# A change to a kernel

A Trainium2 kernel in raw Bass. Each change is traced through the code before it is run; then its result is given, and at the end why.

## The inputs

From the reference program:

~~~python
D_MODEL = 1024
BATCH = 1
SEQ = 2048
DEPTH = 2
DEC_BATCH = 1
DEC_SEQ = 64
PAST_LEN = 2048
CHUNK = 64
N_A_LAYERS = DEPTH // 2
N_B_LAYERS = DEPTH - N_A_LAYERS
D_RNN = D_MODEL
GATE_BLOCK = 256
N_GATE_BLOCKS = D_RNN // GATE_BLOCK
CONV_W = 4
LRU_C = 8.0
HEAD_DIM = 64
N_HEADS = D_MODEL // HEAD_DIM
N_KV = 2
GROUP = N_HEADS // N_KV
WINDOW = 128
WIN_CHUNKS = WINDOW // CHUNK
EPS = 1e-6
NEG = -1e30
kernel_name = "yoco_rglru_swa_sink_stream_step"
_drawn_inputs = setup_inputs
def setup_inputs(seed: int = 0) -> dict:
    key = jax.random.key(seed)
    ks = jax.random.split(key, 32)
    f32 = jnp.float32
    nrm = lambda k, shape, scale: jax.random.normal(k, shape, f32) * scale
    u = jax.random.uniform(ks[14], (N_A_LAYERS, D_RNN), f32, 0.9, 0.999)
    return {
        "x_prompt": nrm(ks[0], (BATCH, SEQ, D_MODEL), 1.0),
        "x_sample": nrm(ks[1], (DEC_BATCH, DEC_SEQ, D_MODEL), 1.0),
        "state_conv": nrm(ks[2], (N_A_LAYERS, DEC_BATCH, CONV_W - 1, D_RNN), 1.0),
        "state_rglru": nrm(ks[3], (N_A_LAYERS, DEC_BATCH, D_RNN), 0.5),
        "cache_k_win": nrm(ks[4], (DEC_BATCH, WINDOW, N_KV, HEAD_DIM), 1.0),
        "cache_v_win": nrm(ks[5], (DEC_BATCH, WINDOW, N_KV, HEAD_DIM), 1.0),
        "norm_a": 1.0 + nrm(ks[6], (N_A_LAYERS, D_MODEL), 0.02),
        "w_in_a": nrm(ks[7], (N_A_LAYERS, D_MODEL, 2 * D_RNN), D_MODEL ** -0.5),
        "conv_w": nrm(ks[8], (N_A_LAYERS, CONV_W, D_RNN), CONV_W ** -0.5),
        "conv_b": nrm(ks[9], (N_A_LAYERS, D_RNN), 0.02),
        "w_gate_x": nrm(ks[10], (N_A_LAYERS, N_GATE_BLOCKS, GATE_BLOCK, GATE_BLOCK), GATE_BLOCK ** -0.5),
        "b_gate_x": nrm(ks[11], (N_A_LAYERS, D_RNN), 0.02),
        "w_gate_a": nrm(ks[12], (N_A_LAYERS, N_GATE_BLOCKS, GATE_BLOCK, GATE_BLOCK), GATE_BLOCK ** -0.5),
        "b_gate_a": nrm(ks[13], (N_A_LAYERS, D_RNN), 0.02),
        "lru_lambda": jnp.log(u) - jnp.log1p(-u),
        "w_out_a": nrm(ks[15], (N_A_LAYERS, D_RNN, D_MODEL), D_RNN ** -0.5),
        "norm_kv": 1.0 + nrm(ks[16], (D_MODEL,), 0.02),
        "w_kv": nrm(ks[17], (D_MODEL, 2 * N_KV * HEAD_DIM), D_MODEL ** -0.5),
        "k_norm": 1.0 + nrm(ks[18], (HEAD_DIM,), 0.02),
        "norm_b": 1.0 + nrm(ks[19], (N_B_LAYERS, D_MODEL), 0.02),
        "w_in_b": nrm(ks[20], (N_B_LAYERS, D_MODEL, 2 * N_HEADS * HEAD_DIM), D_MODEL ** -0.5),
        "q_norm": 1.0 + nrm(ks[21], (N_B_LAYERS, HEAD_DIM), 0.02),
        "sinks": nrm(ks[22], (N_B_LAYERS, N_HEADS), 0.5),
        "w_out_b": nrm(ks[23], (N_B_LAYERS, N_HEADS * HEAD_DIM, D_MODEL), (N_HEADS * HEAD_DIM) ** -0.5),
    }
def setup_inputs(seed=0):
    import zlib
    import numpy as np
    out = dict(_drawn_inputs(seed))
    spreads = {}
    factors = {'b_gate_x': 7.186,
     'b_gate_a': 8.0,
     'norm_kv': 2.853,
     'k_norm': 2.835,
     'norm_b': 8.0,
     'q_norm': 8.0,
     'sinks': 8.0}
    for name, (base, spread) in spreads.items():
        noise = np.random.default_rng([zlib.crc32(name.encode()), seed]).standard_normal(out[name].shape)
        drawn = base * np.exp(spread * noise) if base else spread * noise
        out[name] = __import__('jax').numpy.asarray(drawn.astype(out[name].dtype))
    for name, factor in factors.items():
        out[name] = (out[name] * factor).astype(out[name].dtype)
    return out
~~~

## The kernel

This version passes the check below. Parts that the changes do not touch are left out, as marked.

~~~python
from contextlib import ExitStack
import concourse.bass as bass
from concourse import mybir
from concourse.alu_op_type import AluOpType as ALU
F32 = mybir.dt.float32
F32R = mybir.dt.float32r
ACT = mybir.ActivationFunctionType
AX = mybir.AxisListType
P = 128
D = 1024
NB = D // P
SAMPLE = 64
PROMPT = 2048
TOTAL = SAMPLE + PROMPT
WINDOW = 128
# ... lines 16 to 20 left out
PT = 352
PN = TOTAL // PT
RT = 264
RN = TOTAL // RT
AT = 256
# ... lines 26 to 38 left out
def need(eng, sem, value):
    if isinstance(value, int) and value <= 0:
        return
    eng.wait_ge(sem, value)
# ... lines 43 to 50 left out
def known(s, low, high):
    return low <= s <= high if isinstance(s, int) else True
def cols(start, n):
    return bass.ds(start, n)
def build(nc, A):
    stack = ExitStack()
    with stack:
# ... lines 58 to 61 left out
        def tensors(where):
            def sb(name, shape, dt=F32):
                return where.enter_context(nc.sbuf_tensor(name, shape, dt))
# ... lines 65 to 111 left out
        def project_memory(tag, heads):
            with ExitStack() as own:
                b = tensors(own)
                m = Parts()
                m.tag, m.heads = tag, heads
                m.banks = [bank[(0 if heads else 4) + i] for i in range(4)]
                m.sum_bank = bank[4 if heads else 0]
                m.extra = (b(f"{tag}_w_hi", [P, SLOTS_C, D], F32R), b(f"{tag}_w_lo", [P, SLOTS_C, D], F32R))
                m.x = b(f"{tag}_x", [P, 4 if heads else NB, PT])
                m.hi = [b(f"{tag}_hi{i}", [P, NB, PT], F32R) for i in range(2)]
                m.lo = [b(f"{tag}_lo{i}", [P, NB, PT], F32R) for i in range(2)]
                m.sq = b(f"{tag}_sq", [P, 1, PT])
                m.acc = b(f"{tag}_acc", [P, 1, PT])
                m.std = b(f"{tag}_std", [P, PT])
                m.out = b(f"{tag}_out", [P, 4, PT])
                if not heads:
                    m.xb = b(f"{tag}_xb", [P, 2, PT + 2 * HALO])
                if heads:
                    m.q = b(f"{tag}_q", [P, 4, PT])
                    m.q2 = b(f"{tag}_q2", [P, 2, PT])
                    m.qstd = b(f"{tag}_qstd", [P, PT])
            m.x_hi = sem(f"{tag}_x_hi")
            m.x_lo = sem(f"{tag}_x_lo")
            m.sq_done = sem(f"{tag}_sq_done")
            m.sq_added = sem(f"{tag}_sq_added")
# ... lines 137 to 147 left out
            if not heads:
                m.halo_read, m.conv_step, m.conv_done = sem(f"{tag}_halo_read"), sem(f"{tag}_conv_step"), sem(f"{tag}_conv_done")
                m.halo_set = sem(f"{tag}_halo_set")
            m.x_loaded = sems(f"{tag}_x_loaded", m.x.shape[1])
            m.stored = sems(f"{tag}_stored", m.out.shape[1])
# ... lines 153 to 155 left out
        a1.source, a1.dst, a1.unit, a1.gain, a1.phase = A["xT"], (A["xc"], A["sga"]), U_A1, G_A, 0
        with ExitStack() as own:
# ... lines 158 to 172 left out
            r.sq = b("r_sq", [P, 2, RT])
# ... lines 174 to 187 left out
        r.m2_done = sem("r_m2_done")
        r.ix_done = sem("r_ix_done")
        r.mult_done = sem("r_mult_done")
        r.bx_done = sem("r_bx_done")
        r.scan_done = sem("r_scan_done")
        r.h_kept = sem("r_h_kept")
        r.y_done = sem("r_y_done")
        r.y_high = sem("r_y_high")
        r.y_low = sem("r_y_low")
        r.out_done = sem("r_out_done")
        r.resid_done = sem("r_resid_done")
        r.x1_high = sem("r_x1_high")
        r.x1_low = sem("r_x1_low")
        r.sq_done = sem("r_sq_done")
        r.sq_added = sem("r_sq_added")
        r.kv_mm = sem("r_kv_mm")
        r.ms_done = sem("r_ms_done")
        r.std_done = sem("r_std_done")
        r.rstd_done = sem("r_rstd_done")
        r.kv_read = sem("r_kv_read")
        r.k2_done = sem("r_k2_done")
        r.kms_done = sem("r_kms_done")
        r.kstd_done = sem("r_kstd_done")
        r.krec_done = sem("r_krec_done")
        r.k_done = sem("r_k_done")
        r.v_stored = sem("r_v_stored")
        r.k_stored = sem("r_k_stored")
        b1 = project_memory("b1", True)
        b1.first_weights, b1.next_units = False, 8
        b1.source, b1.dst, b1.unit, b1.gain, b1.phase = A["x1"], (A["qn"], A["sgb"]), U_B1, G_B, 2
        mid.close()
        with ExitStack() as own:
            b = tensors(own)
            m = Parts()
            m.q = [b(f"m_q{i}", [P, AT // CHUNK, NB, CHUNK]) for i in range(2)]
            m.sg = [b(f"m_sg{i}", [P, NB, AT]) for i in range(2)]
            m.k = [b(f"m_k{i}", [P, 2, WINDOW + AT]) for i in range(2)]
            m.vt = [b(f"m_vt{i}", [P, WINDOW + AT]) for i in range(2)]
            m.v = [b(f"m_v{i}", [P, 5, P]) for i in range(2)]
            m.y_hi = [b(f"m_y_hi{i}", [P, NB, AT + SAMPLE], F32R) for i in range(2)]
            m.y_lo = [b(f"m_y_lo{i}", [P, NB, AT + SAMPLE], F32R) for i in range(2)]
            m.p = b("m_p", [P, 2, 4, 192])
            m.pt_a = b("m_pt_a", [P, 512])
            m.pt_b = b("m_pt_b", [P, 512])
            m.y = b("m_y", [P, 2, 4, CHUNK])
            m.xres = b("m_xres", [P, 2, AT + SAMPLE])
            m.out = b("m_out", [P, 2, AT + SAMPLE])
            m.nmax = b("m_nmax", [P, 2, 4])
            m.nm = b("m_nm", [P, 2, 4])
            m.sm = b("m_sm", [P, 2, 4])
            m.es = b("m_es", [P, 2, 4])
            m.den = b("m_den", [P, 2, 4])
            m.dsum = b("m_dsum", [P, 2, 4])
            m.rden = b("m_rden", [P, 2, 4])
        m.tile_loaded = sems("m_tile_loaded", 2)
        m.xres_loaded, m.stored = sems("m_xres_loaded", 2), sems("m_stored", 2)
        m.k_scaled = sem("m_k_scaled")
        m.s_done = sem("m_s_done")
        m.max_done = sem("m_max_done")
        m.nm_done = sem("m_nm_done")
        m.sm_done = sem("m_sm_done")
        m.exp_done = sem("m_exp_done")
        m.es_done = sem("m_es_done")
        m.dsum_done = sem("m_dsum_done")
        m.rden_done = sem("m_rden_done")
        m.p_done = sem("m_p_done")
        m.t_done = sem("m_t_done")
        m.pta_done = sem("m_pta_done")
        m.ptb_done = sem("m_ptb_done")
        m.pv_done = sem("m_pv_done")
        m.y_done = sem("m_y_done")
        m.y_high = sem("m_y_high")
        m.y_low = sem("m_y_low")
        m.vt_done = sem("m_vt_done")
        m.va_done = sem("m_va_done")
        m.vb_done = sem("m_vb_done")
        m.out_done = sem("m_out_done")
        m.added = sem("m_added")
        m.p_zero = sem("m_p_zero")
        m.v_zero = sem("m_v_zero")
# ... lines 268 to 279 stand in the diff
                        t = s - 1
                        if j >= NB:
                            eng.wait_ge(m.silu_done, NB * t + j - NB + 1)
                        elif m.heads:
                            eng.wait_ge(m.q_normed, NB * t + j + 1)
# ... lines 285 to 307 stand in the diff
                    eng.wait_ge(m.ms_done, t + 1)
                    need(eng, m.evacuated, 2 * NB * t)
                    nc.scalar.activation(m.std[:, :], m.sum_bank[:, 0:PT], ACT.Sqrt, scale=1.0 / D,
                                         bias=eps[:, 0:1]).then_inc(m.std_done, 1)
                for j in range(2 * NB):
                    if known(s, 1, PN):
                        if m.heads and j < NB:
                            eng.wait_ge(m.evacuated, 2 * NB * t + j + 1)
# ... lines 316 to 321 stand in the diff
                            need(eng, m.q_normed, NB * t + q)
                            nc.scalar.activation(m.qstd[:, :], bank[5 + q % 2][:, 0:PT], ACT.Sqrt,
# ... lines 324 to 334 stand in the diff
            eng.wait_ge(const_loaded, 16 * N_CONST)
            eng.wait_ge(const_made, 3)
            need(eng, phase_end, m.phase)
            run_steps(eng, 2, PN, PN + 1, body)
        LW_TERMS = 8
        LW_STEPS = 5 + 2 * LW_TERMS + 4
        def decays(eng):
            eng.wait_ge(lw_act, 2)
            steps = [0]
            def step(op):
                steps[0] += 1
                op.then_inc(lw_step, 1)
                eng.wait_ge(lw_step, steps[0])
            e, z, z2, acc, tmp = (lw[:, k, :] for k in (1, 2, 3, 4, 5))
            step(nc.vector.tensor_scalar(tmp, e, 2.0, None, ALU.add))
            step(nc.vector.reciprocal(tmp, tmp))
            step(nc.vector.tensor_tensor(z, e, tmp, ALU.mult))
            step(nc.vector.tensor_tensor(z2, z, z, ALU.mult))
            step(nc.vector.memset(acc, 1.0 / (2 * LW_TERMS + 1)))
            for k in range(LW_TERMS - 1, -1, -1):
                step(nc.vector.tensor_tensor(acc, acc, z2, ALU.mult))
                step(nc.vector.tensor_scalar(acc, acc, 1.0 / (2 * k + 1), None, ALU.add))
            step(nc.vector.tensor_tensor(acc, acc, z, ALU.mult))
            step(nc.vector.tensor_scalar(tmp, vec[:, LAM, :], -1.0, 0.0, ALU.mult, ALU.max))
            step(nc.vector.scalar_tensor_tensor(out=tmp, in0=acc, scalar=2.0, in1=tmp, op0=ALU.mult, op1=ALU.add))
# ... lines 360 to 366 stand in the diff
                nc.vector.scalar_tensor_tensor(out=m.lo[par][:, blk, :], in0=m.x[:, blk % nx, :],
                                               scalar=vec[:, m.gain, blk:blk + 1], in1=m.hi[par][:, blk, :].bitcast(F32),
                                               op0=ALU.mult, op1=ALU.subtract).then_inc(m.x_lo, 1)
                eng.wait_ge(m.sq_done, n + 1)
                if blk == 0:
                    need(eng, m.ms_done, s)
                    nc.vector.tensor_copy(m.acc[:, 0, :], m.sq[:, 0, :]).then_inc(m.sq_added, 1)
                else:
                    eng.wait_ge(m.sq_added, n)
                    nc.vector.tensor_tensor(m.acc[:, 0, :], m.acc[:, 0, :], m.sq[:, 0, :], ALU.add)\
                      .then_inc(m.sq_added, 1)
            def norm_head(t, q):
# ... lines 379 to 386 stand in the diff
                if blk is not None:
                    input_block(s, par, blk)
                if m.first_weights and isinstance(s, int) and s == PN and j == NB:
                    decays(eng)
                unit = project_unit(m, s, j)
                if unit and unit[0] < VECTOR_UNITS:
                    low_part(eng, nc.vector, unit[0])
            def body(s, par):
                t = s - 1
                if known(s, 1, PN):
                    eng.wait_ge(m.std_done, t + 1)
                    nc.vector.reciprocal(m.std[:, :], m.std[:, :]).then_inc(m.rstd_done, 1)
                for j in range(2 * NB):
# ... lines 400 to 408 stand in the diff
                            branch(s, t, j)
                            continue_input(s, par, j)
                            continue
                        if m.heads and j < NB:
# ... lines 413 to 419 stand in the diff
                n, q = NB * t + j, j % 2
                first = isinstance(t, int) and t == 0
                parts = ((0, 0, SAMPLE), (SAMPLE + HALO, SAMPLE, PT - SAMPLE)) if first else ((0, 0, PT),)
                need(eng, m.conv_done, n - 1)
                for w0, o, width in parts:
                    op = nc.vector.tensor_tensor(m.xb[:, q, w0 + HALO:w0 + HALO + width], m.banks[j % 4][:, o:o + width],
                                                 m.std[:, o:o + width], ALU.mult)
                op.then_inc(m.evacuated, 1)
                need(eng, m.halo_set, n - NB + 1)
                nc.vector.tensor_copy(m.xb[:, q, 0:HALO], halo[:, j, :]).then_inc(m.halo_read, 1)
                if first:
                    nc.vector.memset(m.xb[:, q, HALO + SAMPLE:2 * HALO + SAMPLE], 0.0).then_inc(m.halo_read, 1)
                    eng.wait_ge(m.halo_read, 2 * (j + 1))
# ... lines 433 to 446 stand in the diff
                        else:
                            op = nc.vector.scalar_tensor_tensor(out=out, in0=x, scalar=vec[:, CW + tap, j:j + 1],
                                                                in1=out, op0=ALU.mult, op1=ALU.add)
                        if tap < CONV - 1:
                            op.then_inc(m.conv_step, 1)
                op.then_inc(m.conv_done, 1)
                if first:
                    nc.vector.tensor_copy(halo_sample[:, j, :], m.xb[:, q, SAMPLE:SAMPLE + HALO])
                    end = PT + HALO
                else:
                    end = PT
                nc.vector.tensor_copy(halo[:, j, :], m.xb[:, q, end:end + HALO]).then_inc(m.halo_set, 1)
            need(eng, phase_end, m.phase)
            run_steps(eng, 2, PN, PN + 1, body)
        def project_tensor(eng, m):
            def head_sum(t, q):
                eng.wait_ge(m.q2_done, NB * t + q + 1)
                need(eng, m.qstd_done, NB * t + q - 1)
                nc.tensor.matmul(bank[5 + q % 2][:, 0:PT], head_ones[:, :], m.q2[:, q % 2, :], start=True, stop=True)\
                  .then_inc(m.qms_done, 1)
            def body(s, par):
                if not known(s, 1, PN):
                    return
                t, tp = s - 1, 1 - par
                for j in range(2 * NB):
                    eng.wait_ge(w_split, m.unit + j + 1)
                    need(eng, m.evacuated, 2 * NB * t + j - 3)
                    w = slot(j, m.extra)
                    for n, (kt, (pw, px)) in enumerate((kt, q) for kt in range(NB) for q in three):
                        if j == 0 and n % 3 == 0:
                            eng.wait_ge(m.x_lo, NB * t + kt + 1)
                        x = (m.hi, m.lo)[px][tp]
                        mm = nc.tensor.matmul(m.banks[j % 4][:, 0:PT], w[pw][:, kt * P:(kt + 1) * P], x[:, kt, :],
                                              start=(n == 0), stop=(n == 3 * NB - 1))
                    mm.then_inc(m.proj_done, 1)
                    if j == 0:
                        eng.wait_ge(m.sq_added, NB * (t + 1))
                        need(eng, m.std_done, t)
                        nc.tensor.matmul(m.sum_bank[:, 0:PT], ones[:, :], m.acc[:, 0, :], start=True, stop=True)\
                          .then_inc(m.ms_done, 1)
                    if m.heads and 2 <= j < NB + 2:
                        head_sum(t, j - 2)
            eng.wait_ge(const_made, 5)
            eng.wait_ge(const_pool, 2)
            need(eng, phase_end, m.phase)
            run_steps(eng, 2, PN, PN + 1, body)
        VECTOR_UNITS = 4
        def load_unit(eng, u):
            need(eng, w_split, u - 1)
            eng.dma_start(raw[:, u % 2, :], A["weights"][u, :, :]).then_inc(raw_loaded[u % 2], 16)
        def slot_of(u):
            if u < U_GATE:
                return slot(u - U_A1, a1.extra)
            if u < U_B1:
                return slot(u - U_GATE)
            return slot(u - U_B1, b1.extra) if u < U_OUT_B else slot(u - U_OUT_B)
        def high_part(eng, u, freed=None, count=0):
            eng.wait_ge(raw_loaded[u % 2], 16 * (u // 2 + 1))
            if freed is not None:
                eng.wait_ge(freed, count)
            nc.scalar.activation(slot_of(u)[0], raw[:, u % 2, :], ACT.Copy).then_inc(w_high, 1)
        def low_part(eng, ops, u):
            high, low = slot_of(u)
            eng.wait_ge(w_high, u + 1)
            ops.tensor_tensor(low, raw[:, u % 2, :], high.bitcast(F32), ALU.subtract).then_inc(w_split, 1)
        def low_units(eng, first, end):
            for u in range(first, end):
                if u >= VECTOR_UNITS:
# ... lines 515 to 520 stand in the diff
        def project_unit(m, s, j):
            if not isinstance(s, int):
                return None
            if m.first_weights and s == 0 and j in (0, 2, 4, 6, 8):
                return (m.unit + j // 2,)
            if m.first_weights and s == 1 and j + 5 < 2 * NB:
                return (m.unit + 5 + j,)
            if not m.first_weights and s == 0 and j >= SLOTS_A + SLOTS_B:
                return (m.unit + j,)
            if s == PN and 1 <= j <= m.next_units:
                k = j - 1
                return m.unit + 2 * NB + k, m.proj_done, 2 * NB * (PN - 1) + k + 1
            return None
        def recurrent_units(s, g):
            places = {(RN, 0): 0, (RN, 1): 2, (RN, 3): 4, (RN + 1, 0): 6, (RN + 1, 1): 8, (RN + 1, 2): 10,
                      (RN + 1, 3): 12}
            if not isinstance(s, int) or (s, g) not in places:
                return []
            out = []
            for k in (places[s, g], places[s, g] + 1):
                if k < UNITS_GATE:
                    freed, count = r.gates_done, 4 * NG * RN
                elif k < UNITS_GATE + UNITS_OUT_A:
                    freed, count = r.out_done, NB * (RN - 1) + k - UNITS_GATE + 1
                else:
                    freed, count = r.kv_mm, NB * RN
                out.append((U_B1 + k, freed, count))
            return out
        xc_src = A["xc"].rearrange("(b p) t -> p b t", p=P)
        sga_src = A["sga"].rearrange("(b p) t -> p b t", p=P)
        x_src = A["xT"].rearrange("(b p) t -> p b t", p=P)
        x1_dst = A["x1"].rearrange("(b p) t -> p b t", p=P)
        conv0 = A["conv0"].rearrange("(b p) t -> p b t", p=P)
        def back_pair(s, g):
            t, pair, lag = (s - 1, g - 2, 1) if g >= 2 else (s - 2, g + 2, 2)
            return (t, 2 * pair) if known(s, lag, RN - 1 + lag) else None
        def lagged(s, par, g, d):
            if g >= d:
                return (s, par, g - d) if known(s, 0, RN - 1) else None
            return (s - 1, 1 - par, g - d + NG) if known(s, 1, RN) else None
        def recurrent_sync(eng):
            def load_branch(s, g):
                need(eng, r.ix_done, NG * (s - 1) + g + 1)
                eng.dma_start(r.xc[:, g, :, :], xc_src[:, 2 * g:2 * g + 2, cols(s * RT, RT)])\
                   .then_inc(r.xc_loaded[g], 16)
            def load_gate(s, g):
                n, q = NG * s + g, g % 2
                need(eng, r.y_done, n - 1)
                eng.dma_start(r.sg[:, q, :, :], sga_src[:, 2 * g:2 * g + 2, cols(s * RT, RT)])\
                   .then_inc(r.sg_loaded[q], 16)
            def load_x(pair, q):
                t, blk = pair[0], pair[1] + q
                need(eng, r.x1_stored[q], 16 * (NB // 2 * t + blk // 2))
                need(eng, r.sq_done, NB * t + blk - 1)
                need(eng, r.x1_low, NB * t + blk - 1)
                eng.dma_start(r.x1[:, q, :], x_src[:, blk, cols(t * RT, RT)]).then_inc(r.x_loaded[q], 16)
            def store_x1(pair, q):
                t, blk = pair[0], pair[1] + q
                eng.wait_ge(r.resid_done, NB * t + blk + 1)
                eng.dma_start(x1_dst[:, blk, cols(t * RT, RT)], r.x1[:, q, :]).then_inc(r.x1_stored[q], 16)
            def body(s, par):
                for g in range(NG):
                    pair = back_pair(s, g)
                    ahead = back_pair(s, g + 1) if g < NG - 1 else back_pair(s + 1, 0)
                    if g < 2 and known(s, 0, RN - 1):
                        load_branch(s, g + 2)
                    if g >= 2 and known(s, 0, RN - 2):
                        load_branch(s + 1, g - 2)
                    if pair:
                        store_x1(pair, 0)
                    if known(s, 0, RN - 1):
                        load_gate(s, g)
                    if ahead:
                        load_x(ahead, 0)
                    if pair:
                        store_x1(pair, 1)
                    if ahead:
                        load_x(ahead, 1)
                    if known(s, 2, RN + 1) and g == 3:
                        t = s - 2
                        eng.wait_ge(r.kv_read, 2 * (t + 1))
                        eng.dma_start(A["v"][:, cols(t * RT, RT)], r.v[:, :]).then_inc(r.v_stored, 16)
                        eng.wait_ge(r.k_done, t + 1)
                        eng.dma_start(A["k"][:, cols(t * RT, RT)], r.k[:, :]).then_inc(r.k_stored, 16)
# ... lines 605 to 608 left out
            eng.wait_ge(a1.halo_set, NB * PN)
# ... lines 610 to 620 left out
        def recurrent_vector(eng):
# ... lines 622 to 626 left out
            def one_minus(s, par, g):
                n, q = NG * s + g, g % 2
                eng.wait_ge(r.a2_done, n + 1)
                nc.vector.scalar_tensor_tensor(out=r.th[:, q, :, :], in0=r.tr[:, q, :, :], scalar=1.0,
                                               in1=r.th[:, q, :, :], op0=ALU.add, op1=ALU.mult).then_inc(r.m2_done, 1)
            def gated_input(s, par, g):
                n, q = NG * s + g, g % 2
                eng.wait_ge(r.gates_read, 4 * n + 4)
                nc.vector.scalar_tensor_tensor(out=r.ti[:, q, :, :], in0=r.ti[:, q, :, :], scalar=1.0,
                                               in1=r.xc[:, g, :, :], op0=ALU.add, op1=ALU.mult).then_inc(r.ix_done, 1)
            def scan(s, par, g):
# ... lines 638 to 641 left out
                for blk in range(2):
                    c = 2 * g + blk
                    if first:
                        nc.vector.tensor_tensor_scan(r.th[:, q, blk, 0:SAMPLE], r.a[:, q, blk, 0:SAMPLE],
                                                     r.ti[:, q, blk, 0:SAMPLE], vec[:, H0, c:c + 1],
                                                     ALU.mult, ALU.add)
                        i = nc.vector.tensor_tensor_scan(r.th[:, q, blk, SAMPLE:RT], r.a[:, q, blk, SAMPLE:RT],
                                                         r.ti[:, q, blk, SAMPLE:RT], 0.0, ALU.mult, ALU.add)
                    else:
                        i = nc.vector.tensor_tensor_scan(r.th[:, q, blk, :], r.a[:, q, blk, :], r.ti[:, q, blk, :],
                                                         h_last[:, c:c + 1], ALU.mult, ALU.add)
# ... lines 653 to 662 left out
            def residual(pair, q):
# ... lines 664 to 671 left out
                nc.vector.tensor_scalar(r.x1_hi[:, q, :], r.x1[:, q, :], vec[:, G_KV, blk:blk + 1], None, ALU.mult)\
                  .then_inc(r.x1_high, 1)
                need(eng, r.sq_added, mth - 1)
                nc.vector.tensor_tensor(r.sq[:, q, :], r.x1[:, q, :], r.x1[:, q, :], ALU.mult).then_inc(r.sq_done, 1)
                eng.wait_ge(r.x1_high, mth + 1)
                nc.vector.scalar_tensor_tensor(out=r.x1_lo[:, q, :], in0=r.x1[:, q, :],
                                               scalar=vec[:, G_KV, blk:blk + 1], in1=r.x1_hi[:, q, :].bitcast(F32),
                                               op0=ALU.mult, op1=ALU.subtract).then_inc(r.x1_low, 1)
            def add_square(pair, q):
                t, blk = pair[0], pair[1] + q
                mth = NB * t + blk
                eng.wait_ge(r.sq_done, mth + 1)
                if blk == 0:
                    need(eng, r.ms_done, t)
                    nc.vector.tensor_copy(r.acc[:, :], r.sq[:, q, :]).then_inc(r.sq_added, 1)
                else:
                    eng.wait_ge(r.sq_added, mth)
                    nc.vector.tensor_tensor(r.acc[:, :], r.acc[:, :], r.sq[:, q, :], ALU.add).then_inc(r.sq_added, 1)
            def tail_read(t):
# ... lines 691 to 696 left out
                nc.vector.tensor_tensor(r.k[:, :], bank[6][:, 0:RT], r.rstd[:, :], ALU.mult).then_inc(r.kv_read, 1)
                need(eng, r.v_stored, 16 * t)
                nc.vector.tensor_tensor(r.v[:, :], bank[7][:, 0:RT], r.rstd[:, :], ALU.mult).then_inc(r.kv_read, 1)
                eng.wait_ge(r.kv_read, 2 * t + 1)
                need(eng, r.kms_done, t)
                nc.vector.tensor_tensor(r.k2[:, :], r.k[:, :], r.k[:, :], ALU.mult).then_inc(r.k2_done, 1)
            def tail_norm(t):
# ... lines 704 to 706 left out
                nc.vector.scalar_tensor_tensor(out=r.k[:, :], in0=r.k[:, :], scalar=vec[:, KN, 0:1], in1=r.std[:, :],
                                               op0=ALU.mult, op1=ALU.mult).then_inc(r.k_done, 1)
            def body(s, par):
                for g in range(NG):
                    one, two, pair = lagged(s, par, g, 1), lagged(s, par, g, 2), back_pair(s, g)
                    if known(s, 0, RN - 1):
# ... lines 713 to 723 left out
                    if known(s, 2, RN + 1) and g == 2:
                        tail_read(s - 2)
                    if known(s, 2, RN + 1) and g == 3:
# ... lines 727 to 733 left out
        def recurrent_scalar(eng):
# ... lines 735 to 738 left out
            def gates(s, g):
                n, q = NG * s + g, g % 2
                need(eng, r.scan_done, 2 * (n - 1))
                for mat, dst in enumerate((r.ti, r.tr)):
                    for blk in range(2):
                        c = 2 * g + blk
                        eng.wait_ge(r.gates_done, 4 * n + 2 * mat + blk + 1)
                        nc.scalar.activation(dst[:, q, blk, :], bank[2 * mat + blk][:, 0:RT], ACT.Tanh, scale=0.5,
# ... lines 747 to 758 left out
                nc.scalar.activation(r.tr[:, q, :, :], r.a[:, q, :, :], ACT.Square).then_inc(r.a2_done, 1)
            def body(s, par):
                for g in range(NG):
# ... lines 762 to 764 left out
                    if known(s, 2, RN + 1) and g == 2:
# ... lines 766 to 769 left out
                    if known(s, 2, RN + 1) and g == 3:
# ... lines 771 to 774 left out
                    if known(s, 0, RN - 1):
# ... lines 776 to 780 left out
        def recurrent_gpsimd(eng):
# ... lines 782 to 787 left out
            def output(s, par, g):
# ... lines 789 to 791 left out
                nc.gpsimd.tensor_tensor(r.th[:, q, :, :], r.th[:, q, :, :], r.sg[:, q, :, :], ALU.mult)\
# ... lines 793 to 797 left out
            def scan_input(s, par, g):
# ... lines 799 to 801 left out
                nc.gpsimd.tensor_tensor(r.ti[:, q, :, :], r.ti[:, q, :, :], r.th[:, q, :, :], ALU.mult)\
                  .then_inc(r.bx_done, 1)
            def body(s, par):
                for g in range(NG):
                    one, two = lagged(s, par, g, 1), lagged(s, par, g, 2)
                    if known(s, 0, RN - 1):
# ... lines 808 to 814 left out
        def recurrent_tensor(eng):
# ... lines 816 to 856 left out
            def token_sum(t):
                eng.wait_ge(r.sq_added, NB * (t + 1))
# ... lines 859 to 867 left out
            def body(s, par):
                for g in range(NG):
                    pair, tail = back_pair(s, g), known(s, 2, RN + 1)
# ... lines 871 to 878 left out
                    if tail and g == 3:
                        key_sum(s - 2, not known(s, 2, RN))
                    if known(s, 0, RN - 1):
# ... lines 882 to 904 left out
        def out_block(s, i):
            if i == 0:
                return (s - 2, 7) if known(s, 3, LAST) else None
            return (s - 1, i - 1) if known(s, 2, LAST - 1) else None
        def attention_sync(eng):
            def tile(s, par):
# ... lines 911 to 925 left out
                for j in range(AT // CHUNK):
                    eng.dma_start(m.q[par][:, j, :, :], q_src[:, :, cols(at + j * CHUNK, CHUNK)]).then_inc(done, 16)
                eng.dma_start(m.sg[par][:, :, :], sgb_src[:, :, cols(at, AT)]).then_inc(done, 16)
                first = isinstance(s, int) and s == 1
                w0, width = (WINDOW, AT) if first else (0, WINDOW + AT)
                for e in range(2):
                    eng.dma_start(m.k[par][e * HEAD:(e + 1) * HEAD, :, w0:w0 + width],
                                  k_src[:, :, cols(at - WINDOW + w0, width)]).then_inc(done, 16)
                eng.dma_start(m.vt[par][:, w0:w0 + width], A["v"][:, cols(at - WINDOW + w0, width)]).then_inc(done, 16)
            def body(s, par):
                if known(s, 0, AN):
                    tile(s, par)
                for i in range(units(s) if known(s, 0, AN) else 1):
                    ob = out_block(s, i)
                    if ob and known(s, 0, AN):
                        ts, blk = ob
                        load_residual(ts, blk)
            def load_residual(ts, blk):
                nth = NB * (ts - 1) + blk
                need(eng, m.added, nth - 1)
                eng.dma_start(m.xres[:, blk % 2, 0:AT], x1_dst[:, blk, cols((ts - 1) * AT + SAMPLE, AT)])\
# ... lines 947 to 956 left out
            for q in range(2):
                eng.wait_ge(m.stored[q], 16 * (4 * (AN - 1) + 8))
# ... lines 959 to 970 left out
        def attention_tensor(eng):
# ... lines 972 to 1027 left out
            def output(ts, tp, blk, width):
# ... lines 1029 to 1033 left out
                for n, (kt, (pw, px)) in enumerate((kt, c) for kt in range(NB) for c in three):
                    mm = nc.tensor.matmul(bank[7][:, 0:width], w[pw][:, kt * P:(kt + 1) * P],
                                          (m.y_hi, m.y_lo)[px][tp][:, kt, 0:width], start=(n == 0),
# ... lines 1037 to 1060 left out
        def attention_vector(eng):
            def scale_keys(s, par):
# ... lines 1063 to 1066 left out
                nc.vector.tensor_scalar(m.k[par][:, :, w0:w1], m.k[par][:, :, w0:w1], kq_scale[:, 0:1], None,
                                        ALU.mult).then_inc(m.k_scaled, 1)
# ... lines 1069 to 1086 left out
            def normalise(s, par, i):
# ... lines 1088 to 1094 left out
                for k in range(4):
                    op = nc.vector.tensor_scalar(m.p[:, q, k, :], m.p[:, q, k, :], m.rden[:, q, k:k + 1], None, ALU.mult)
# ... lines 1097 to 1106 left out
            def gate(s, par, i):
# ... lines 1108 to 1111 left out
                nc.vector.tensor_tensor(m.y[:, q, :, :], bank[6][:, 0:AT].rearrange("p (b t) -> p b t", b=4),
                                        m.sg[par][:, 4 * n:4 * n + 4, c0:c0 + CHUNK], ALU.mult).then_inc(m.y_done, 1)
                eng.wait_ge(m.y_done, u + 1)
                dst = y_part(m.y_hi, s, par, i)
                nc.vector.tensor_copy(dst, m.y[:, q, :, :]).then_inc(m.y_high, 1)
            def add(ts, blk, width):
# ... lines 1118 to 1121 left out
                need(eng, m.stored[q], 16 * (4 * (ts - 1) + each * (blk // 2)))
                nc.vector.tensor_tensor(m.out[:, q, 0:width], bank[7][:, 0:width], m.xres[:, q, 0:width], ALU.add)\
# ... lines 1124 to 1159 left out
        def attention_scalar(eng):
            def store(ts, blk, width):
                nth = NB * (ts - 1) + blk
                eng.wait_ge(m.added, nth + 1)
                eng.dma_start(y_dst[:, blk, cols((ts - 1) * AT + SAMPLE, AT)], m.out[:, blk % 2, 0:AT])\
                   .then_inc(m.stored[blk % 2], 16)
                if width > AT:
                    eng.dma_start(y_dst[:, blk, 0:SAMPLE], m.out[:, blk % 2, AT:width]).then_inc(m.stored[blk % 2], 16)
# ... lines 1168 to 1262 left out
        def _(eng):
# ... lines 1264 to 1271 left out
            nc.vector.tensor_scalar(neg_sink[:, :], sink[:, :], -1.0, None, ALU.mult).then_inc(const_made, 1)
            nc.vector.tensor_scalar(kq_scale[:, :], vec[:, QN, 0:1], HEAD ** -0.5, None, ALU.mult)\
              .then_inc(const_made, 1)
            nc.vector.tensor_scalar(half_bias[:, :, :], vec[:, B_X:B_A + 1, :], 0.5, None, ALU.mult)\
# ... lines 1276 to 1293 left out
def layout(inputs):
    import numpy as np
    g = {k: np.asarray(v) for k, v in inputs.items()}
    def columns(w):
        n = w.shape[1] // P
# ... lines 1299 to 1305 left out
    def heads(v):
        return np.tile(np.tile(v, 2)[:, None], (1, NB))
    vec = np.stack([blocks(g["norm_a"][0]), blocks(g["norm_kv"]), blocks(g["norm_b"][0]), blocks(g["b_gate_x"][0]),
                    blocks(g["b_gate_a"][0]), blocks(g["lru_lambda"][0]), blocks(g["conv_b"][0]),
                    blocks(g["state_rglru"][0, 0]), heads(g["k_norm"]), heads(g["q_norm"][0])]
# ... lines 1311 to 1321 left out
def program(nc):
    aps = {}
    for kind, group in (("ExternalInput", INPUTS), ("ExternalOutput", OUTPUTS), ("Internal", SCRATCH)):
        for name, shape in group.items():
            aps[name] = nc.dram_tensor(f"{name}_dram", shape, F32, kind=kind).ap()
# ... lines 1327 to 1346 left out
~~~

## The check

Each version is built for the chip and then run in the instruction-level simulator with its race detector on. The run must end, and the outputs must be finite and agree with the reference within bounds. A version can fail by a data race, a semaphore race, a deadlock, NaN or inf, wrong values, a read of memory that it has not written, or a refusal by the build. The simulator fills memory that was never written with NaN and refuses most reads of bytes that still belong to an earlier tile.

## Change 1, to the kernel above

~~~diff
--- before.py
+++ after.py
@@ -268,12 +268,13 @@
         three = ((0, 0), (0, 1), (1, 0))
         def project_sync(eng, m):
             src = m.source.rearrange("(b p) t -> p b t", p=P)
-            nx, no = m.x.shape[1], m.out.shape[1]
+            nx = m.x.shape[1]
             def body(s, par):
                 for j in range(2 * NB):
                     if known(s, 0, PN - 1) and j < NB:
                         blk = j
-                        need(eng, m.x_lo, 8 * s + blk + 1 - nx)
+                        need(eng, m.x_lo, NB * s + blk + 1 - nx)
+                        need(eng, m.sq_done, NB * s + blk + 1 - nx)
                         eng.dma_start(m.x[:, blk % nx, :], src[:, blk, cols(s * PT, PT)])\
                            .then_inc(m.x_loaded[blk % nx], 16)
                     if known(s, 1, PN):
@@ -285,23 +286,23 @@
                         else:
                             eng.wait_ge(m.conv_done, NB * t + j + 1)
                         dst = m.dst[j // NB].rearrange("(b p) t -> p b t", p=P)
-                        eng.dma_start(dst[:, j % NB, cols(t * PT, PT)], m.out[:, j % no, :])\
-                           .then_inc(m.stored[j % no], 16)
+                        eng.dma_start(dst[:, j % NB, cols(t * PT, PT)], m.out[:, place(j), :])\
+                           .then_inc(m.stored[place(j)], 16)
             run_steps(eng, 2, PN, PN + 1, body)
-            for i in range(no):
-                eng.wait_ge(m.stored[i], 16 * PN * 2 * NB // no)
+            for stored in m.stored:
+                eng.wait_ge(stored, 16 * PN * NB // 2)
             eng.sem_inc(phase_end, 1)
         def project_scalar(eng, m):
-            nx, no = m.x.shape[1], m.out.shape[1]
+            nx = m.x.shape[1]
             def input_block(s, par, blk):
                 n = NB * s + blk
                 eng.wait_ge(m.x_loaded[blk % nx], 16 * ((NB // nx) * s + blk // nx + 1))
-                need(eng, m.sq_added, n)
-                nc.scalar.activation(m.sq[:, 0, :], m.x[:, blk % nx, :], ACT.Square).then_inc(m.sq_done, 1)
                 if blk == 0:
                     need(eng, m.proj_done, 2 * NB * (s - 1))
                 nc.scalar.activation(m.hi[par][:, blk, :], m.x[:, blk % nx, :], ACT.Copy,
                                      scale=vec[:, m.gain, blk:blk + 1]).then_inc(m.x_hi, 1)
+                need(eng, m.sq_added, n)
+                nc.scalar.activation(m.sq[:, 0, :], m.x[:, blk % nx, :], ACT.Square).then_inc(m.sq_done, 1)
             def body(s, par):
                 t = s - 1
                 if known(s, 1, PN):
@@ -316,6 +317,10 @@
                             need(eng, m.qms_done, NB * t + j - 1)
                             nc.scalar.activation(m.q2[:, j % 2, :], m.q[:, j % 4, :], ACT.Square)\
                               .then_inc(m.q2_done, 1)
+                    blk = input_place(s, j)
+                    if blk is not None:
+                        input_block(s, par, blk)
+                    if known(s, 1, PN):
                         if m.heads and 2 <= j < NB + 2:
                             q = j - 2
                             eng.wait_ge(m.qms_done, NB * t + q + 1)
@@ -324,11 +329,8 @@
                                                  scale=1.0 / HEAD, bias=eps[:, 0:1]).then_inc(m.qstd_done, 1)
                         if j >= NB:
                             eng.wait_ge(m.evacuated, 2 * NB * t + j + 1)
-                            nc.scalar.activation(m.out[:, j % no, :], m.out[:, j % no, :], ACT.Silu)\
+                            nc.scalar.activation(m.out[:, place(j), :], m.out[:, place(j), :], ACT.Silu)\
                               .then_inc(m.silu_done, 1)
-                    blk = input_place(s, j)
-                    if blk is not None:
-                        input_block(s, par, blk)
                     unit = project_unit(m, s, j)
                     if unit:
                         high_part(eng, *unit)
@@ -360,7 +362,7 @@
             nc.vector.tensor_scalar(neg_decay[:, :], tmp, -4.0, None, ALU.mult)
             nc.vector.tensor_scalar(decay[:, :], tmp, 4.0, None, ALU.mult).then_inc(lw_step, 1)
         def project_vector(eng, m):
-            nx, no = m.x.shape[1], m.out.shape[1]
+            nx = m.x.shape[1]
             def input_block(s, par, blk):
                 n = NB * s + blk
                 eng.wait_ge(m.x_hi, n + 1)
@@ -379,8 +381,8 @@
                 eng.wait_ge(m.qstd_done, NB * t + q + 1)
                 nc.vector.reciprocal(m.qstd[:, :], m.qstd[:, :]).then_inc(m.qrec_done, 1)
                 eng.wait_ge(m.qrec_done, NB * t + q + 1)
-                need(eng, m.stored[q % no], 16 * ((2 * NB // no) * t + q // no))
-                nc.vector.tensor_tensor(m.out[:, q % no, :], m.q[:, q % 4, :], m.qstd[:, :], ALU.mult)\
+                need(eng, m.stored[place(q)], stored_before(t, q))
+                nc.vector.tensor_tensor(m.out[:, place(q), :], m.q[:, q % 4, :], m.qstd[:, :], ALU.mult)\
                   .then_inc(m.q_normed, 1)
             def continue_input(s, par, j):
                 blk = input_place(s, j)
@@ -400,9 +402,11 @@
                     if known(s, 1, PN):
                         eng.wait_ge(m.rstd_done, t + 1)
                         eng.wait_ge(m.proj_done, 2 * NB * t + j + 1)
+                        if m.heads and NB <= j < NB + 3:
+                            norm_head(t, j - 3)
                         if j >= NB:
-                            need(eng, m.stored[j % no], 16 * ((2 * NB // no) * t + j // no))
-                            dst = m.out[:, j % no, :]
+                            need(eng, m.stored[place(j)], stored_before(t, j))
+                            dst = m.out[:, place(j), :]
                         elif m.heads:
                             dst = m.q[:, j % 4, :]
                         else:
@@ -413,7 +417,7 @@
                             need(eng, m.q_normed, NB * t + j - 3)
                         nc.vector.tensor_tensor(dst, m.banks[j % 4][:, 0:PT], m.std[:, :], ALU.mult)\
                           .then_inc(m.evacuated, 1)
-                        if m.heads and 3 <= j < NB + 3:
+                        if m.heads and 3 <= j < NB:
                             norm_head(t, j - 3)
                     continue_input(s, par, j)
             def branch(s, t, j):
@@ -433,14 +437,14 @@
                 else:
                     eng.wait_ge(m.halo_read, NB + n + 1)
                 eng.wait_ge(m.evacuated, 2 * NB * t + j + 1)
-                need(eng, m.stored[j % no], 16 * ((2 * NB // no) * t + j // no))
+                need(eng, m.stored[place(j)], stored_before(t, j))
                 base = 6 * j if first else 3 * NB + 3 * n
                 for tap in range(CONV):
                     if tap:
                         eng.wait_ge(m.conv_step, base + len(parts) * tap)
                     for w0, o, width in parts:
                         x = m.xb[:, q, w0 + tap:w0 + tap + width]
-                        out = m.out[:, j % no, o:o + width]
+                        out = m.out[:, place(j), o:o + width]
                         if tap == 0:
                             op = nc.vector.tensor_scalar(out, x, vec[:, CW, j:j + 1], vec[:, CB, j:j + 1],
                                                          ALU.mult, ALU.add)
@@ -515,6 +519,10 @@
                     low_part(eng, nc.gpsimd, u)
                 if u + 2 < UNITS:
                     load_unit(eng, u + 2)
+        def place(j):
+            return 2 * (j // NB) + j % 2
+        def stored_before(t, j):
+            return 16 * (NB // 2 * t + j % NB // 2)
         def input_place(s, j):
             blk = j if isinstance(s, int) and s == 0 else j - 3
             return blk if known(s, 0, PN - 1) and 0 <= blk < NB else None
~~~

### Trace

1. Hunks in order.
 - Sync, input: drops `no`; the refill of `m.x[:, blk % nx, :]` waits on `m.x_lo` (8 spelt NB) and now also on `m.sq_done`.
 - Sync, output: `m.out` slot and `m.stored` index go from `j % no` to `place(j)`; the final wait is recast.
 - Scalar `input_block`: the `m.hi` Copy moves ahead of the Square into `m.sq`, and the `m.sq_added` wait moves with the Square.
 - Scalar body: `input_block` moves ahead of the `m.qstd` Sqrt and the Silu.
 - Vector `norm_head`: slot and count change.
 - Vector body: `norm_head(t, j - 3)` for j = 8, 9, 10 moves ahead of the evacuation; the slot for j >= NB changes.
 - Vector `branch`: output slot and count change.
 - New helpers `place` and `stored_before`.

2. Names. Both helpers are defined at the level of `input_place`, inside `build`, so closures called later find them. Is `no` still read? The hunks show every former use (sync store, final wait, Silu, `norm_head`, evacuation, `branch`), each replaced. `m.out` has shape `[P, 4, PT]` and `m.stored` has 4 entries. `place(j)` gives 0,1,0,1... for j = 0..7 and 2,3,2,3... for j = 8..15, which is in range.

3. Store counts. Each slot is used 4 times a tile. `stored_before(t, j)` = 16*(4t + (j%8)//2): j=0 gives 64t, j=2 gives 64t+16, j=7 gives 64t+48, j=15 gives 64t+48. These equal the stores made earlier from that slot. The final wait is 16*PN*4, the same number as 16*PN*16//4. With t in a register the expression is still a constant times t plus a constant. Two stores in flight on one semaphore would break the count, since by the Trainium skill's DMA page only the full increment of 16 means landed data, and a second DMA's early increments can fill it. The rewrite of a slot waits for its previous store, and the next store waits for that rewrite (`q_normed`, `conv_done` or `silu_done`), so one is in flight at most.

4. Could the refill overwrite `m.x` under a reader? Three reads exist: the Copy, the Square and the vector `m.lo` operation. The last waits `eng.wait_ge(m.x_hi, n + 1)`, so `x_lo` covers the Copy. The Square formerly preceded the Copy, and now does not. The new line `need(eng, m.sq_done, NB * s + blk + 1 - nx)` covers it. For b1 (nx = 4), blk 4 at s = 0 waits for 1, which is block 0's Square; blk 0 at s = 1 waits for 5, which is block 4 of tile 0. For a1 (nx = 8), blk 0 at s = 1 waits for 1. The counts match.

5. `m.sq` is a single buffer. Square n still waits `need(eng, m.sq_added, n)`, so the vector read of n-1 has ended. The vector side waits `sq_done` n+1 before `m.acc`, independent of order with the Copy. `m.hi[par]` at blk 0 still waits `proj_done` 16(s-1), which covers tile s-2's matmuls. Later blocks come after that wait on the same queue.

6. Does the scalar reorder make a cycle? At scalar j the block is j-3; its Square needs `sq_added` from vector step j-1. Vector step j-1 for b1 runs `norm_head(j-4)`, which needs `qstd_done` for q = j-4, issued at scalar j-2. Example j = 7: block 4 needs vector step 6, whose `norm_head(3)` needs scalar step 5. No dependence points forward. The Sqrt at j = 7 (q = 5) needs `q_normed` 5, from vector step 7's `norm_head(4)`, whose `qstd` came at scalar 6.

7. The input's `x_loaded`: sync loads blk after storing outputs 0..blk-1. b1, blk 7 is consumed at scalar 10; its load follows store 6, which needs `q_normed` 7 from vector step 9. That needs the Sqrt for q = 6 at scalar 8, earlier. Blk 6 at scalar 9 follows store 5, from vector step 8, needing the Sqrt at scalar 7. Blk 3 at scalar 6 follows store 2, from vector 5, needing scalar 4. All resolve backwards.

8. The tightest point of the new slots: vector step 10 evacuates into slot 2 and needs store 8. Sync reaches store 8 only after store 7, which needs `q_normed` 8, that is `norm_head(7)`, run at vector step 10. Is it before the evacuation? The added lines `if m.heads and NB <= j < NB + 3: norm_head(t, j - 3)` stand above the `m.stored` wait, so yes. `norm_head(7)` needs the Sqrt at scalar 9, which needs `head_sum(7)` at tensor step 9 (its q2 comes from scalar 7) and `q_normed` 7 from vector 9. Store 8 also needs Silu 8, at scalar 8 after evacuation 8. Evacuation 8 at vector step 8 needs only the previous tile's stores. No cycle.

9. Slots 0 and 1 now recur every 2 units. `norm_head(2)` at vector 5 needs store 0, with `q_normed` 1 from vector 3. `norm_head(6)` at vector 9 needs store 4 (`q_normed` 5, vector 7); sync passes the load of blk 4 first, needing block 0's `x_lo` and `sq_done` from step 3. In a1, `branch` j = 2 needs store 0 after conv 0; j = 7 needs store 5, reached after loads 0..5, which need only the previous tile's blocks and `conv_done` up to 6.

10. a1 for j >= 8: evacuation 10 needs Silu 8. Scalar 8 runs input block 5 first, needing `sq_added` 5 from vector 7 and load 5 after conv 4. Sync reaches store 8 after conv 7. At s = 1 `high_part` stays after the Silu and feeds unit 5 + j, five ahead of the tensor queue's need. At s = PN there is no input block, and unit j-1 waits for projection j-1, which needs only evacuations up to j-5.

11. Does moving `norm_head` expose data? For j = 8..10 the destination is `m.out` slots 2 and 3, while `norm_head` writes slots 1, 0, 1 and reads `m.q`, last overwritten at j = 7. `m.q[1..3]` hold heads 5..7. The producer of `m.q` is ordered by evacuated, q2, `qms_done`, `qstd_done`. The `m.qstd` rewrite still waits `q_normed`. PSUM banks 5 and 6 and the projection banks keep their waits; the tensor queue at step 10 needs evacuation 7, done at vector 7.

12. Values: the same arithmetic on the same operands. In-place Silu waits for its own evacuation, and the store waits `silu_done` 8t + j - 7. Shapes and space are unchanged.

13. Weighing: no access was found unordered and no cycle was found. The riskiest new dependence is vector step 10 on store 8, closed by running `norm_head(7)` ahead of it; the riskiest access is the refill of `m.x` against the later Square, closed by the new `m.sq_done` wait. The forecast is a pass.

Verdict before the run: it passes the check (chance of passing: 91 in 100).

### Result

The version passed the check.

## Why change 1 passed

A near version failed with a data race:

~~~text
RaceCondition: Single-core race (core 0)
WRITE(a1_x) without proper synchronization with prior op READ(a1_x) which is Activation instruction #4, but this WRITE is only synchronized with Activation instructions through #3. The current op is SDMA packets on HWDGE queue of SP (qSPDynamicHW) engines 0,1,2,3,4,5,6,7,8,9,10,11,12,13,14,15 (#11 on engine 0).
Prior Instruction I-4966 : ACT Activation out=[dt.float32@a1_sq_set:[[352, 128], [1, 352]]] in=[dt.float32@a1_x_set:[[2816, 128], [1, 352]], 0, 1, 0] func=ActivationFunctionType.Square  update:S[a1_sq_done]++1
[cut]
~~~

From that version to this one:

~~~diff
--- before.py
+++ after.py
@@ -274,5 +274,6 @@
                     if known(s, 0, PN - 1) and j < NB:
                         blk = j
-                        need(eng, m.x_lo, 8 * s + blk + 1 - nx)
+                        need(eng, m.x_lo, NB * s + blk + 1 - nx)
+                        need(eng, m.sq_done, NB * s + blk + 1 - nx)
                         eng.dma_start(m.x[:, blk % nx, :], src[:, blk, cols(s * PT, PT)])\
                            .then_inc(m.x_loaded[blk % nx], 16)
@@ -402,4 +403,6 @@
                         eng.wait_ge(m.rstd_done, t + 1)
                         eng.wait_ge(m.proj_done, 2 * NB * t + j + 1)
+                        if m.heads and NB <= j < NB + 3:
+                            norm_head(t, j - 3)
                         if j >= NB:
                             need(eng, m.stored[place(j)], stored_before(t, j))
@@ -415,5 +418,5 @@
                         nc.vector.tensor_tensor(dst, m.banks[j % 4][:, 0:PT], m.std[:, :], ALU.mult)\
                           .then_inc(m.evacuated, 1)
-                        if m.heads and 3 <= j < NB + 3:
+                        if m.heads and 3 <= j < NB:
                             norm_head(t, j - 3)
                     continue_input(s, par, j)
~~~

The riskiest spot is the refill of `m.x[:, blk % nx, :]`. Three operations read each block: the ScalarE Copy, the ScalarE Square and the vector operation into `m.lo`. In the earlier passing kernel the Square stood ahead of the Copy on ScalarE's in-order queue. `m.x_lo`, whose vector operation waits for `m.x_hi`, therefore covered all three.

Change 1 issues the Square after the Copy. The vector engine raises `m.x_lo` before its own `eng.wait_ge(m.sq_done, n + 1)`, so `m.x_lo` no longer says anything about the Square of the same block. The added `need(eng, m.sq_done, NB * s + blk + 1 - nx)` closes that gap.

The near version had only the `m.x_lo` wait. In a1 (nx = 8) the refill of block 0 at s = 1 waits for 8 + 0 + 1 - 8 = 1, which Copy 0 and the `m.lo` operation satisfy. The message names the pair: I-4966, `func=ActivationFunctionType.Square` reading `a1_x`, Activation #4, against an SDMA write ordered only through #3. Here #3 is likely the Copy of the same block, and the block is likely 0.

The deciding rule comes from the code and the message: a buffer's refill must be ordered after every one of its readers.

On a chip. No chip run of this version is shown, and a pass in the simulator leaves that open.

The trace in hindsight. The forecast was right. Step 4 decided it: it listed the three readers and found the `m.sq_done` wait, with counts 1, 5 and 1 that recount correctly.

Step 11 is inexact in "needs evacuation 7, done at vector 7": step 10's own wait, `2 * NB * t + j - 3` at j = 10, is 16t + 7, so its last unit is 6, from vector step 6. Evacuation 7 is needed only through `head_sum(7)`, earlier on the tensor queue, whose `m.q2` input waits for it.

Step 8 is false in "needs only the previous tile's stores": that holds for evacuation 8's own wait of 64t, but `norm_head(4)` stands earlier on the queue and waits for 64t + 32, stores 0 and 2 of this tile. Neither error opens a cycle.

Step 10 rests partly on a1's unprinted `first_weights` and `next_units`. The pass settles the cycle doubts of steps 6 to 10 for the simulator.

To carry over. When a reorder moves one reader of a buffer behind another on an engine's queue, list every reader and check that the refill waits on a semaphore raised by, or ordered after, the reader that is now last.
